# A change to a kernel

A Trainium2 kernel in Tile. Each change is traced through the code before it is run; then its result is given, and at the end why.

## The inputs

From the reference program:

~~~python
D_MODEL = 1024
BATCH = 1
SEQ = 512
DEPTH = 2
GRID_W = 64
NA_HEADS = 8
NA_HEAD_DIM = 64
NA_WIDTH = NA_HEADS * NA_HEAD_DIM
NA_ROWS = 8
NA_COLS = 16
Q_BLOCK_COLS = 16
KEY_BAND_COLS = Q_BLOCK_COLS + NA_COLS
N_COL_BLOCKS = GRID_W // Q_BLOCK_COLS
F_GROUPS = 4
F_GROUP_DIM = 128
F_WIDTH = F_GROUPS * F_GROUP_DIM
IN_COLS = 3 * NA_WIDTH + F_WIDTH + 2 * D_MODEL
D_FF = 2816
RMS_EPS = 1e-6
kernel_name = "hybrid_na_fnet_macaron_encoder"
_drawn_inputs = setup_inputs
def setup_inputs(seed: int = 0) -> dict:
    key = jax.random.key(seed)
    ks = jax.random.split(key, 20)
    L, D, F = DEPTH, D_MODEL, D_FF
    def w(k, shape, fan_in, mult=1.0):
        return jax.random.normal(k, shape, jnp.float32) * (mult * fan_in ** -0.5)
    def gain(k, shape):
        return 1.0 + 0.05 * jax.random.normal(k, shape, jnp.float32)
    return {
        "x": jax.random.normal(ks[0], (BATCH, SEQ, D), jnp.float32),
        "ffn1_norm": gain(ks[1], (L, D)),
        "ffn1_w_in": w(ks[2], (L, D, 2 * F), D),
        "ffn1_w_out": w(ks[3], (L, F, D), F),
        "mix_norm": gain(ks[4], (L, D)),
        "mix_w_in": w(ks[5], (L, D, IN_COLS), D),
        "mix_gate_bias": 0.1 * jax.random.normal(ks[6], (L, 2, D), jnp.float32),
        "na_rpb": 0.5 * jax.random.normal(ks[7], (L, NA_HEADS, 2 * NA_ROWS - 1, 2 * NA_COLS - 1), jnp.float32),
        "na_w_out": w(ks[8], (L, NA_WIDTH, D), NA_WIDTH),
        "f_w_out": w(ks[9], (L, F_WIDTH, D), F_WIDTH),
        "mix_w_o": w(ks[10], (L, D, D), D),
        "ffn2_norm": gain(ks[11], (L, D)),
        "ffn2_w_in": w(ks[12], (L, D, 2 * F), D),
        "ffn2_w_out": w(ks[13], (L, F, D), F),
        "final_norm": gain(ks[14], (D,)),
    }
def setup_inputs(seed=0):
    import zlib
    import numpy as np
    out = dict(_drawn_inputs(seed))
    spreads = {}
    factors = {'mix_gate_bias': 2.792}
    for name, (base, spread) in spreads.items():
        noise = np.random.default_rng([zlib.crc32(name.encode()), seed]).standard_normal(out[name].shape)
        drawn = base * np.exp(spread * noise) if base else spread * noise
        out[name] = __import__('jax').numpy.asarray(drawn.astype(out[name].dtype))
    for name, factor in factors.items():
        out[name] = (out[name] * factor).astype(out[name].dtype)
    return out
~~~

## The kernel

This version passes the check below. Parts that the changes do not touch are left out, as marked.

~~~python
from contextlib import ExitStack, nullcontext
import numpy as np
import concourse.bass as bass
import concourse.tile as tile
from concourse import mybir
from concourse._compat import with_exitstack
F32 = mybir.dt.float32
F32R = mybir.dt.float32r
BF16 = mybir.dt.bfloat16
I32 = mybir.dt.int32
AF = mybir.ActivationFunctionType
ALU = mybir.AluOpType
AX = mybir.AxisListType
P = 128
D = 1024
T = 512
L = 2
DT = D // P
TB = T // P
# ... lines 20 to 26 left out
AHEAD = 2
# ... lines 28 to 33 left out
def _granules():
    names, at = [], {}
    def put(*key):
        at[key] = len(names)
        names.append(key)
# ... lines 39 to 77 left out
):
    nc = tc.nc
    V, S, G, PE = nc.vector, nc.scalar, nc.gpsimd, nc.tensor
# ... lines 81 to 83 left out
    wp = ctx.enter_context(tc.tile_pool(name="wp", bufs=1))
    kp = ctx.enter_context(tc.tile_pool(name="kp", bufs=1))
    pp = ctx.enter_context(tc.tile_pool(name="pp", bufs=8, space=bass.MemoryType.PSUM))
# ... lines 87 to 91 left out
    def slot(dt=F32, s="k", shape=(4, 256)):
        return kp.tile([P, *shape], dt, tag="k", name=nm(s), bufs=23)
    def hilo(s):
        t = slot(F32R, s, (2, T))
        return t[:, 0, :], t[:, 1, :]
    def bank(s="ps"):
        return pp.tile([P, T], F32, tag="ps", name=nm(s))
    def pair(s="ps"):
        return [bank(s), bank(s)]
    x = cp.tile([P, TB, D], F32, tag="x", name="x")
# ... lines 102 to 106 left out
    warm = slot(BF16, "warm", (T,))
    V.memset(warm, 0.0)
    S.activation(warm[:, 0:1], ones, AF.Tanh)
# ... lines 110 to 112 left out
    class Raw:
        def __init__(self, key, n=1024, plus=None):
            self.key, self.n, self.plus, self.t = key, n, plus, None
        def load(self, parts=1):
            if self.t is None:
# ... lines 118 to 123 left out
    class Item:
# ... lines 125 to 135 left out
        def prep(self, nxt):
            n = self.raw.n
            hi = wp.tile([P, 1024], F32R, tag="whi", name=nm("whi"), bufs=3)[:, 0:n]
# ... lines 139 to 141 left out
            if self.neg:
                S.activation(hi, t, AF.Copy, scale=-1.0)
                self.last = V.scalar_tensor_tensor(lo, t, -1.0, hi.bitcast(F32), ALU.mult, ALU.subtract)
            else:
                for c in range(0, n, n // self.parts):
                    cs = slice(c, c + n // self.parts)
                    S.activation(hi[:, cs], t[:, cs], AF.Copy)
                    if nxt:
                        nxt.summed()
                    self.last = V.tensor_tensor(lo[:, cs], t[:, cs], hi[:, cs].bitcast(F32), ALU.subtract)
# ... lines 152 to 154 left out
    def stage_items():
        items, st = [], 0
        def add(*a, **k):
            items.append(Item(*a, stage=st, **k))
# ... lines 159 to 216 left out
    class Stream:
# ... lines 218 to 222 left out
        def fetch(self, to):
            n = len(self.items)
            while self.loaded < min(to, n) and self.items[self.loaded].stage <= self.stage:
                self.items[self.loaded].load()
                self.loaded += 1
        def prep(self, to):
            n = len(self.items)
            while self.prepped < min(to, n) and self.items[self.prepped].stage <= self.stage:
                self.fetch(self.prepped + self.depth)
                ahead = self.items[self.prepped + 1 : min(self.prepped + 2, self.loaded)]
                self.items[self.prepped].prep(ahead[0] if ahead else None)
# ... lines 234 to 239 left out
        def next(self, ahead=AHEAD):
            self.prep(self.pos + 1 + ahead)
            it = self.items[self.pos]
            self.pos += 1
            return it.out
    ws = Stream()
    raw_pool = [None]
    def mm3(ps, lh, ll, rh, rl, start, stop, again=False):
        PE.matmul(ps, lh, rh, start=start, stop=False, skip_group_check=again)
        PE.matmul(ps, lh, rl, start=False, stop=False, skip_group_check=again)
        PE.matmul(ps, ll, rh, start=False, stop=stop, skip_group_check=again)
    def split(hi, lo, src, scale=None):
        if scale is None:
            S.activation(hi, src, AF.Copy)
            V.tensor_tensor(lo, src, hi.bitcast(F32), ALU.subtract)
            return
        S.activation(hi, src, AF.Copy, scale=scale)
        V.scalar_tensor_tensor(lo, src, scale, hi.bitcast(F32), ALU.mult, ALU.subtract)
# ... lines 258 to 268 left out
    class Norm:
# ... lines 270 to 278 left out
        def squares(self, i, j, bs=(0, 1)):
            for tb in [2 * j + b for b in bs]:
                junk = sp.tile([P, T], BF16, tag="junk", name=nm("junk"), bufs=2)
                k = 4 * i + tb
                S.activation(junk, x[:, tb, i * T : (i + 1) * T], AF.Square, accum_out=self.ssq[:, k : k + 1])
        def tiles(self, i):
            if self.h[i] is None:
                self.h[i] = np_.tile([P, 4, T], F32R, tag="xh", name=nm("xh"), bufs=2)
                self.l[i] = np_.tile([P, 4, T], F32R, tag="xl", name=nm("xl"), bufs=2)
        def given(self, i, k, src):
            self.tiles(i)
            g = self.gain(4 * i + k)
            split(self.h[i][:, k, :], self.l[i][:, k, :], src, g)
            for j in range(2):
                if (i, j) not in self.raw:
                    self.raw[i, j] = slot(F32, "xr")
                V.tensor_scalar(self.raw[i, j][:, k, :], src[:, j * 256 : (j + 1) * 256], g, None, ALU.mult)
        def later(self, *quads):
            self.due += quads
        def settle(self):
            while self.due:
                self.quad(*self.due.pop(0))
        def quad(self, i, j):
            self.quad_high(i, j)()
        def quad_high(self, i, j):
# ... lines 304 to 306 left out
            raw = self.raw[i, j] = slot(F32, "xr")
            for k2 in range(2):
# ... lines 309 to 313 left out
                for k in range(2):
                    kt = 2 * k2 + k
                    S.activation(raw[:, kt, :], tr[:, k, :], AF.Copy, scale=self.gain(4 * i + kt))
            S.activation(hq, raw, AF.Copy)
            return lambda: V.tensor_tensor(lq, raw, hq.bitcast(F32), ALU.subtract)
# ... lines 319 to 321 left out
        def terms(self, tb):
            e, f = small("e", 1), small("ef", 1)
            V.tensor_scalar(e, self.ssq[:, tb : tb + 1], 1.0 / D, EPS, ALU.mult, ALU.add)
            V.tensor_scalar(f, e, -0.5, None, ALU.mult)
            return e, f
        def inverse(self, tb, e, f):
            b = self.ssq[:, 4 + tb : 5 + tb]
            q, mh, r, t = small("sq", 1), small("mh", 1), small("inv", 1), small("rt", 1)
            self.inv[tb] = r
            S.activation(q, b, AF.Sqrt, scale=1.0 / D, bias=e)
            yield
            V.tensor_scalar(mh, b, -0.5 / D, f, ALU.mult, ALU.add)
            V.reciprocal(r, q)
            yield
            V.tensor_scalar(t, r, r, mh, ALU.mult, ALU.mult)
            V.tensor_scalar(r, t, 1.5, r, ALU.add, ALU.mult)
            yield
        def inverses(self, a):
# ... lines 340 to 343 left out
            yield
            V.tensor_scalar(ms, ms, 1.0 / D, EPS, ALU.mult, ALU.add)
            S.activation(q, ms, AF.Sqrt)
            yield
            V.reciprocal(r, q)
            yield
            V.tensor_tensor(t, r, r, ALU.mult)
            yield
            V.scalar_tensor_tensor(t, t, -0.5, ms, ALU.mult, ALU.mult)
            yield
            V.scalar_tensor_tensor(r, t, 1.5, r, ALU.add, ALU.mult)
            yield
# ... lines 356 to 364 left out
        def rstd_steps(self):
# ... lines 366 to 369 left out
            S.activation(q, ms, AF.Sqrt)
            yield
# ... lines 372 to 375 left out
            yield
# ... lines 377 to 381 left out
        def spread(self, R):
# ... lines 383 to 385 left out
            src = bass.AP(tensor=row.tensor, offset=row.offset, ap=[[0, P], [1, T]])
            G.dma_start(out=R, in_=src)
    def late_low(parts, again=False):
        for ps, lh, ll, rh, _, start, _ in parts:
            PE.matmul(ps, lh, rh, start=start, stop=False, skip_group_check=again)
            PE.matmul(ps, ll, rh, start=False, stop=False, skip_group_check=again)
        for ps, lh, _, _, rl, _, stop in parts:
            PE.matmul(ps, lh, rl, start=False, stop=stop, skip_group_check=again)
    def product(ps, acts, kts, start, stop=True, again=False, hook=None, by_block=False, ahead=AHEAD):
        h, l, off = acts
        n = (len(kts) + 1) // 2
        def granule(i, w, b):
            res = []
            for k, kt in enumerate(kts[2 * i : 2 * i + 2]):
                c, z = slice(off + b * P, off + (b + 1) * P), slice(k * T, (k + 1) * T)
                res.append((
# ... lines 402 to 405 left out
        if by_block:
            w = [ws.next() for _ in range(n)]
# ... lines 408 to 411 left out
        for i in range(n):
            w = ws.next(AHEAD if i < n - 1 else ahead)
# ... lines 414 to 420 left out
    def product_T(ps, acts, start):
        h, l, off = acts
        c = slice(off, off + 256)
        wh, wl = ws.next()
        for part in range(2):
            for m in range(2):
                to = ps[:, m * 256 : (m + 1) * 256]
                for k in range(4):
                    z = slice(k * 256 + m * P, k * 256 + (m + 1) * P)
                    if part:
                        PE.matmul(to, wl[:, z], h[:, k, c], start=False, stop=k == 3, skip_group_check=True)
                    else:
                        one = start and m == 0 and k == 0
                        PE.matmul(to, wh[:, z], h[:, k, c], start=one, stop=False, skip_group_check=True)
                        PE.matmul(to, wh[:, z], l[:, k, c], start=False, stop=False, skip_group_check=True)
# ... lines 436 to 438 left out
    def parts(src, s):
        h, l = slot(F32R, s + "h"), slot(F32R, s + "l")
        split(h, l, src)
        return h, l, 0
    K4 = list(range(4))
    def snap(ps):
        t = slot(F32, "sn", (2, T))
        for b in range(2):
            S.activation(t[:, b, :], ps[b], AF.Copy)
        return t
    def less(ps, t):
        for b in range(2):
            res = V.tensor_tensor(t[:, b, :], ps[b], t[:, b, :], ALU.subtract)
        return res
    def combos(norm, t4):
# ... lines 454 to 459 left out
        def combine(m):
            p, a, b, op = {
                5: ((0, 0), (0, 0), (0, 1), ALU.subtract),
                7: ((0, 1), (0, 1), (1, 1), ALU.subtract),
                6: ((0, 0), (1, 1), (0, 0), ALU.add),
                4: ((1, 0), (1, 0), (0, 0), ALU.subtract),
            }[m]
            V.tensor_tensor(raw[p], raw[a], raw[b], op)
            yield
            if m != 4 or not t4:
                acts[m] = (slot(F32R, f"t{m}h"), slot(F32R, f"t{m}l"), 0)
            h, l, _ = acts[m]
            S.activation(h, raw[p], AF.Copy)
            yield
            V.tensor_tensor(l, raw[p], h.bitcast(F32), ALU.subtract)
            yield
        return acts, combine
    def stage_ffn(norm, nxt, late):
        hx, lx = norm.h, norm.l
        at = {}
        def at_tile(h, j, c):
            if (h, j, c) not in at:
                at[h, j, c] = slot(F32, "at")
            return at[h, j, c]
        def to_at(a, j, f0, n):
            for q in range(0, n, 2):
# ... lines 486 to 491 left out
                if places[1] == (h, c, i + 1):
                    S.activation(at_tile(h, j, c)[:, i : i + 2, :], tr, AF.Copy)
                else:
                    for k, (h, c, i) in enumerate(places):
                        S.activation(at_tile(h, j, c)[:, i, :], tr[:, k, :], AF.Copy)
# ... lines 497 to 500 left out
        def plain(kt, w, kk, js):
            wh, wl = w
            c = slice(kk * T, (kk + 1) * T)
            i, k = divmod(kt, 4)
            parts = []
            for j in js:
                for b in range(2):
                    t = slice((2 * j + b) * P, (2 * j + b + 1) * P)
                    parts.append((pcl[j][b], hx[i][:, k, t], lx[i][:, k, t], wh[:, c], wl[:, c], kt == 0, kt == DT - 1))
# ... lines 510 to 514 left out
        if first:
            for g in range(2):
                w = ws.next()
                for kk in range(2):
                    plain(2 * g + kk, w, kk, (0, 1))
            w2 = [ws.next(), ws.next()]
# ... lines 521 to 524 left out
            with tc.manual_schedule(engines={mybir.EngineType.DVE, mybir.EngineType.Activation}):
                b11, b12, b21, b22 = raw[0, 0], raw[0, 1], raw[1, 0], raw[1, 1]
                V.tensor_tensor(b11, b11, b12, ALU.subtract)
                V.tensor_tensor(b12, b12, b22, ALU.subtract)
# ... lines 529 to 533 left out
                V.tensor_tensor(b21, b21, b22, ALU.subtract)
                acts[6] = parts(b22, "t2")
                ws.prep(ws.pos + 3)
# ... lines 537 to 540 left out
        def plain_out():
            for j in range(2):
                th = slot(F32, "th", (2, 256))
                for b in range(2):
                    c = 2 * j + b
                    S.activation(th[:, b, :], pcl[j][b][:, 0:256], AF.Tanh, scale=norm.rh[:, c : c + 1])
# ... lines 547 to 551 left out
                late_at.append((th, j, 0, 2))
        def settle_at():
            while late_at:
                to_at(*late_at.pop(0))
        def gate(g, j):
            th = slot(F32, "th", (2, T))
            for b in range(2):
                c = 2 * j + b
                S.activation(th[:, b, :], g[:, b, :], AF.Tanh, scale=norm.rh[:, c : c + 1])
# ... lines 561 to 568 left out
        def hl(src, c, s):
            n = len(CHUNK[0][c])
            h, l = slot(F32R, s + "h"), slot(F32R, s + "l")
            split(h[:, 0:n, :], l[:, 0:n, :], src)
# ... lines 573 to 576 left out
        def update(ps, i, j, sign, bs=(0, 1)):
# ... lines 578 to 581 left out
        for c in range(3):
            steps.append((1, c, lambda c=c: part(0, 0, c)))
        for c in range(3):
            steps.append((2, c, lambda c=c: part(1, 0, c)))
        for c in range(3):
            steps.append((5, c, lambda c=c: comb(part(0, 0, c), part(0, 0, c), part(0, 1, c), ALU.subtract)))
            steps.append((6, c, lambda c=c: comb(part(0, 0, c), part(0, 0, c), part(1, 1, c), ALU.add)))
            steps.append((7, c, lambda c=c: comb(part(0, 1, c), part(0, 1, c), part(1, 1, c), ALU.subtract)))
            steps.append((3, c, lambda c=c: part(1, 1, c)))
        for c in range(3):
            steps.append((4, c, lambda c=c: comb(part(1, 0, c), part(1, 0, c), part(0, 0, c), ALU.subtract)))
# ... lines 593 to 610 left out
        def half_gate(g, j):
            r = R[:, j * 256 : (j + 1) * 256].unsqueeze(1).to_broadcast([P, 2, 256])
            th = slot(F32, "th", (2, 256))
            V.tensor_tensor(g, g, r, ALU.mult)
            S.activation(th, g, AF.Tanh, scale=0.5)
            V.scalar_tensor_tensor(g, th, 1.0, g, ALU.add, ALU.mult)
            return r
        def half_times(g, r, u, to, j):
            V.tensor_tensor(to, u, r, ALU.mult)
            V.tensor_tensor(at_tile(0, j, 0)[:, 0:2, :], g, to, ALU.mult)
        def first_block():
            f0 = 2
            def snap_T(ps):
                t = slot(F32, "sn", (2, 256))
                S.activation(t, ps.rearrange("p (m t) -> p m t", m=2), AF.Copy)
                return t
            def less_T(ps, t):
                V.tensor_tensor(t, ps.rearrange("p (m t) -> p m t", m=2), t, ALU.subtract)
# ... lines 629 to 632 left out
            if len(norm.due) == 2:
                norm.quad(*norm.due.pop(0))
# ... lines 635 to 639 left out
            sb = snap(pb)
# ... lines 641 to 660 left out
            less(pa, sb)
# ... lines 662 to 666 left out
            times(z2, [sb[:, 0, :], sb[:, 1, :]], 1)
# ... lines 668 to 675 left out
            late_at.extend([(z2, 1, f0, 4), (z1, 0, f0, 4)])
        if not first:
            R = slot(F32, "R", (2, T))[:, 0, :]
            first_block()
        for jb in range(0 if first else 1, NB):
            f0 = 2 + 4 * jb
            if first and jb == 0:
                with tc.manual_schedule(engines={mybir.EngineType.DVE, mybir.EngineType.Activation}):
# ... lines 684 to 692 left out
                    sb = snap(pb)
                    norm.rstd()
            else:
                pa, pb, s1, sb = two(jb)
# ... lines 697 to 706 left out
            less(pa, sb)
# ... lines 708 to 710 left out
            times(z2, [sb[:, 0, :], sb[:, 1, :]], 1)
# ... lines 712 to 717 left out
        if late or nxt.mix:
            tc.keep_in_program_order(S.activation(small("sq", 1), ones, AF.Sqrt))
        ps = {}
        for i, (m, c, _) in enumerate(steps):
# ... lines 722 to 727 left out
            if m == 4 and c == 0 and nxt.mix:
                make(i + 2)
                ws.finish_stage()
                swap_pools(1)
            product(
                ps[key], made.pop(i), list(range(len(CHUNK[0][c]))), c == 0 and m in (1, 2, 3, 5, 7), c == 2,
# ... lines 734 to 750 left out
            if m == 4 and c == 0 and late:
                gf[0] = slot(F32, "gf", (D,))
# ... lines 753 to 774 left out
            elif late:
                with (
                    tc.issue_after(ws.items[-1].last.ins),
                    tc.manual_schedule(engines={mybir.EngineType.DVE, mybir.EngineType.Activation}),
                ):
                    ready = nxt.inverses(2)
                    next(ready)
                    gained(2, 0)
                    next(ready)
# ... lines 784 to 786 left out
                    scaled(nxt, 2)
                    update(ps[7], 1, 0, 1, (0,))
                    nxt.squares(1, 0, (0,))
                    root = [nxt.inverse(b, *nxt.terms(b)) for b in range(2)]
                    next(root[0])
                    gained(3, 0)
                    gained(3, 1)
                    scaled(nxt, 3)
                    update(ps[7], 1, 0, 1, (1,))
                    nxt.squares(1, 0, (1,))
                    next(root[1])
                    next(root[0])
                    gained(0, 0)
                    next(root[0])
                    gained(0, 1)
                    scaled(nxt, 0)
                    next(root[1])
                    next(root[1])
# ... lines 805 to 813 left out
    def half(tb, i=None):
        c = slice(0, D) if i is None else slice(i * T, (i + 1) * T)
        return ob[tb][:, c], x[:, tb, c], gf[0][:, c], out[:, tb, c]
    def gained(tb, i):
        if tb not in ob:
            ob[tb] = slot(F32, "o", (D,))
        o_, v, g, _ = half(tb, i)
        V.tensor_tensor(o_, v, g, ALU.mult)
    def scaled(norm, tb):
        o_, _, _, to = half(tb)
        S.activation(o_, o_, AF.Copy, scale=norm.inv[tb])
        nc.sync.dma_start(out=to, in_=o_)
    def whole(norm, tb, i):
        if tb not in ob:
            ob[tb] = slot(F32, "o", (D,))
        o_, v, g, to = half(tb, i)
        V.scalar_tensor_tensor(o_, v, norm.inv[tb], g, ALU.mult, ALU.mult)
        nc.sync.dma_start(out=to, in_=o_)
    def stage_mixer(l, norm, nxt):
# ... lines 833 to 842 left out
        def constants():
            for _ in range(2):
                dfs.append(hilo("dft"))
            rt = slot(F32, "rot", (2, T))
            for hl in range(2):
                for c in range(2):
                    tc.keep_in_program_order(G.dma_start(out=dfs[c][hl], in_=dft[hl, c]))
                src = bass.AP(tensor=rot.tensor, offset=rot.offset + hl * T, ap=[[0, P], [1, T]])
                rots.append(rt[:, hl, :])
                tc.keep_in_program_order(G.dma_start(out=rots[hl], in_=src))
        def proj_T(scale, ahead=AHEAD):
            ps = bank()
            wh, wl = ws.next(ahead)
            for kt in range(DT):
                c = slice(kt * P, (kt + 1) * P)
                mm3(ps, wh[:, c], wl[:, c], *xs[kt], kt == 0, kt == DT - 1)
            def out():
                t = tmp(s="q")
                V.tensor_tensor(t, ps, R, ALU.mult)
                hi, lo = hilo("q")
                if scale is None:
                    S.activation(hi, t, AF.Copy)
                else:
                    S.activation(hi, t, AF.Copy, scale=scale)
                def rest():
                    if scale is None:
                        V.tensor_tensor(lo, t, hi.bitcast(F32), ALU.subtract)
                    else:
                        V.scalar_tensor_tensor(lo, t, scale, hi.bitcast(F32), ALU.mult, ALU.subtract)
# ... lines 872 to 877 stand in the diff
            steps = {m: combine(m) for m in (5, 6, 7, 4)}
            def step(m, n=1):
                for _ in range(n):
                    next(steps[m])
            step(5)
            def t1():
                step(5, 2)
                norm.squares(1, 0)
            pa = pair("A")
            product(pa, acts[1], K4, True, hook=t1)
            root = norm.rstd_steps()
            next(root)
            ws.items[ws.prepped + 1].summed()
            next(root)
            norm.spread(R)
            ws.prep(ws.pos + 3)
            low10 = norm.quad_high(*norm.due.pop(0))
            s1 = snap(pa)
            norm.low01()
            step(6, 2)
            pb = pair("B")
            product(pb, acts[5], K4, True, hook=low10)
            sb = snap(pb)
            S.activation(small("sq", 1), ones, AF.Exp)
# ... lines 902 to 913 left out
            q1 = proj_T(DH**-0.5)
            k0 = k0()
            less(pc, s1)
            k[0] = k0()
            product(pb, acts[3], K4, False, again=True)
            q1 = q1()
            less(pb, s2)
            uh, ul = slot(F32R, "uh", (2, T)), slot(F32R, "ul", (2, T))
            S.activation(uh, s2, AF.Copy)
            q[1] = q1()
            norm.flip()
            product(pa, acts[7], K4, False, again=True, hook=lambda: V.tensor_tensor(ul, s2, uh.bitcast(F32), ALU.subtract))
            constants()
            S.activation(mir, mirror, AF.Copy)
            flipped = []
            for c in range(2):
                pm = bank()
                PE.matmul(pm, mir, uh[:, 1 - c, :], start=True, stop=False)
                PE.matmul(pm, mir, ul[:, 1 - c, :], start=False, stop=True)
                t = tmp(s="uf")
                S.activation(t, pm, AF.Copy, scale=norm.rflip[:, c : c + 1])
                flipped.append(t)
            less(pa, sb)
            k1 = proj_T(None)
            us, rest = [[], []], []
            for c in range(2):
                for op in (ALU.add, ALU.subtract):
                    w = tmp(s="ue")
                    V.scalar_tensor_tensor(w, s1[:, c, :], norm.r[:, c : c + 1], flipped[c], ALU.mult, op)
                    hi, lo = hilo("u")
                    S.activation(hi, w, AF.Copy)
                    us[c].append((hi, lo))
                    rest.append((lo, w, hi))
                    if len(rest) > 1:
                        l_, w_, h_ = rest.pop(0)
                        V.tensor_tensor(l_, w_, h_.bitcast(F32), ALU.subtract)
            product(pa, acts[4], K4, False, again=True)
            ws.depth = FETCH
            return us, rest[0], k1, [pa[0], pa[1], sb[:, 0, :], sb[:, 1, :]]
        def four_pos(g):
            ps = bank()
            gs = slice(g * P, (g + 1) * P)
            for par in range(2):
                cs = slice(par * 256, (par + 1) * 256)
                for c in range(2):
                    uh, ul = u[c][par]
                    dh, dl = dfs[c]
                    mm3(ps[:, cs], uh[:, gs], ul[:, gs], dh[:, cs], dl[:, cs], c == 0, c == 1)
            return ps
        def rotated(ps, hook=None):
            m1, m2, b_ = tmp(s="m1"), tmp(s="m2"), tmp(s="bt")
            V.tensor_tensor(m1, ps, rots[0], ALU.mult)
            V.tensor_tensor(m2, ps, rots[1], ALU.mult)
            if hook:
                hook()
            V.tensor_tensor(b_[:, 0:256], m1[:, 0:256], m2[:, 256:512], ALU.add)
            V.tensor_tensor(b_[:, 256:512], m1[:, 256:512], m2[:, 0:256], ALU.subtract)
            return b_
        def high_of(t, s):
            hi, lo = hilo(s)
            S.activation(hi, t, AF.Copy)
            def low_of():
                V.tensor_tensor(lo, t, hi.bitcast(F32), ALU.subtract)
                return hi, lo
            return low_of
        def four_ch(b):
            bh, bl = b
            p1, p2 = bank(), bank()
            mm3(p1[:, 0:258], ch[:, 0, 0, :], ch[:, 0, 1, :], bh[:, 0:258], bl[:, 0:258], True, True)
            mm3(p2[:, 0:256], ch[:, 1, 0, :], ch[:, 1, 1, :], bh[:, 256:512], bl[:, 256:512], True, True)
            return p1, p2
        def four_q(p2):
            qs = tmp(s="fq")
            V.memset(qs[:, 0:1], 0.0)
            S.activation(qs[:, 1:256], p2[:, 1:256], AF.Copy)
            return qs
        def four_y(p1, qs):
            y = tmp(s="fy")
            V.tensor_tensor(y[:, 0:256], p1[:, 0:256], qs[:, 0:256], ALU.subtract)
# ... lines 993 to 995 left out
        def four_high(y):
            hi, lo = hilo("y")
            yv = y.rearrange("p (r b c) -> p b r c", r=8, b=8)
            hv = hi.rearrange("p (b r c) -> p b r c", b=8, r=8)
            S.activation(hv, yv, AF.Copy)
            def low_of():
                V.tensor_tensor(lo.rearrange("p (b r c) -> p b r c", b=8, r=8), yv, hv.bitcast(F32), ALU.subtract)
# ... lines 1003 to 1005 left out
        def bias_for(hp):
            bms[hp] = []
            for e in range(2):
                res = mp.tile([P, 3, 256], F32, tag="bm", name=nm("bm"), bufs=4)
                nc.sync.dma_start(out=res, in_=bias_in[(l * NH + 2 * hp + e)])
                bms[hp].append(res)
        def att_scores(i):
            hp, pr = divmod(i, 2)
            (qh, ql), (kh, kl) = q[hp], k[hp]
            ps = [bank(), bank()]
            for jj in range(2):
                j = 2 * pr + jj
                ks = slice(BAND[j] * 64, BAND[j] * 64 + 256)
                qs = slice(j * P, (j + 1) * P)
                for i, (a, b) in enumerate(((qh, kh), (qh, kl), (ql, kh))):
                    for e in range(2):
                        r = slice(64 * e, 64 * e + 64)
                        PE.matmul(
                            ps[e][:, jj * 256 : (jj + 1) * 256], a[r, qs], b[r, ks], start=i == 0, stop=i == 2
                        )
            return ps
        class Probs:
# ... lines 1028 to 1032 left out
            def maxes(self, e):
                hp, pr = divmod(self.i, 2)
                for jj in range(2):
                    c, z = slice(jj * 256, (jj + 1) * 256), 2 * e + jj
                    V.tensor_tensor_reduce(
                        self.s[e][:, c], self.ps[e][:, c], bms[hp][e][:, pr + jj, :], -1.0, -NEG, ALU.add, ALU.min,
                        self.nmx[:, z : z + 1],
                    )
            def exps(self, e):
                for jj in range(2):
                    c, z = slice(jj * 256, (jj + 1) * 256), 2 * e + jj
                    t = self.s[e][:, c]
                    S.activation(t, t, AF.Exp, scale=-1.0, bias=self.nmx[:, z : z + 1], accum_out=self.sm[:, z : z + 1])
            def inverse(self, e):
                V.reciprocal(self.rs[:, 2 * e : 2 * e + 2], self.sm[:, 2 * e : 2 * e + 2])
            def scaled(self, e):
                for jj in range(2):
                    c, z = slice(jj * 256, (jj + 1) * 256), 2 * e + jj
                    S.activation(self.s[e][:, c], self.s[e][:, c], AF.Copy, scale=self.rs[:, z : z + 1])
        def att_probs(i, ps):
            p_ = Probs(i, ps)
            for e in range(2):
                p_.maxes(e)
            for e in range(2):
                p_.exps(e)
                p_.inverse(e)
            for e in range(2):
                p_.scaled(e)
            return p_.s
        def transposed(s_):
            res = []
            for jj in range(2):
                pt = bank()
                for e in range(2):
                    for c in range(2):
                        PE.transpose(
                            pt[:, (2 * c + e) * P : (2 * c + e + 1) * P],
                            s_[e][:, jj * 256 + c * P : jj * 256 + (c + 1) * P], ident,
                        )
                res.append(pt)
            return res
        def att_trans(s_):
            res = []
            for pt in transposed(s_):
                hi, lo = hilo("p")
                with tc.high_priority():
# ... lines 1079 to 1085 stand in the diff
            for jj in range(2):
                ph, pl = p_[jj]
                for c in range(2):
# ... lines 1089 to 1094 stand in the diff
                r = slice(64 * e, 64 * e + 64)
                split(oh[r], ol[r], pv[r, :, e, :])
# ... lines 1097 to 1103 stand in the diff
                    pt_[i] = att_trans(sc.pop(i))
            if hp < 4:
                ps = [att_scores(i) for i in (2 * hp, 2 * hp + 1)]
                for i, p in zip((2 * hp, 2 * hp + 1), ps):
                    sc[i] = att_probs(i, p)
        def rows_of(src, tb, w, kts=range(4), ps=None):
            ps = bank() if ps is None else ps
            t = slice(tb * P, (tb + 1) * P)
            for kt in kts:
                h_, l_ = src[kt]
                wh, wl = w[kt // 2]
                c = slice((kt % 2) * T, (kt % 2 + 1) * T)
# ... lines 1116 to 1125 stand in the diff
                        two = [rows_of(src, b, w, (0, 1, 2)) for b in range(2)]
                ps = rows_of(src, tb, w, (3,), two[tb]) if ahead and tb < 2 else rows_of(src, tb, w)
                S.activation(to[i, tb // 2][:, tb % 2, :], ps, AF.Copy)
                yield
        def gate_block(i, bias, acts, after):
            r = norm.r
            def arg(src, which, j):
                t = src if src is not None else slot(F32, "ga", (2, T))
                for b in range(2):
                    c = 2 * j + b
                    V.scalar_tensor_tensor(
                        t[:, b, :], pa[b] if src is None else t[:, b, :], r[:, c : c + 1],
                        bias[which][:, i * T : (i + 1) * T], ALU.mult, ALU.add,
                    )
                S.activation(t, t, AF.Tanh, scale=0.5)
                return t
            def gated(t, y):
                V.scalar_tensor_tensor(y, t, 1.0, y, ALU.add, ALU.mult)
            done = []
            def both(j):
                if j in done and (i, j) in ns:
                    V.tensor_tensor(fs[i, j], fs[i, j], ns[i, j], ALU.add)
                done.append(j)
            def with_f(t, j):
                gated(t, fs[i, j])
# ... lines 1151 to 1158 left out
            for m in ORDER:
# ... lines 1160 to 1163 left out
                elif m == 5:
                    pb = pair("B")
                    product(pb, acts[5], K4, True)
                    sb = snap(pb)
# ... lines 1168 to 1176 left out
                elif m == 7:
                    product(pa, acts[7], K4, False, again=True)
                    less(pa, sb)
                    with_f(arg(sb, 1, 1), 1)
                elif m == 3:
                    product(pb, acts[3], K4, False, again=True)
                    less(pb, s2)
                    with_n(arg(s2, 0, 1), 1)
                else:
                    product(pa, acts[4], K4, False, again=True)
                    with_f(arg(None, 1, 0), 0)
                if m in after:
                    after[m]()
            return ga if (i, 0) not in ns else [fs[i, 0], fs[i, 1]]
        def merge(i, ga, w, j):
            for b in range(2):
                ps = rows_of(o, 2 * j + b, w)
                g = ga[j][:, b, :]
                V.scalar_tensor_tensor(g, g, 1.0, ps, ALU.add, ALU.mult)
            V.tensor_tensor(ga[j], ga[j], fs[i, j], ALU.add)
        mq = {}
        def to_channels(i, ga, j):
            mq[i, j] = slot(F32, "mq")
            for q in range(2):
                tr = bank("tr").rearrange("p (a b) -> p a b", a=2)
                for k in range(2):
                    for b in range(2):
                        d = (2 * q + k) * P
                        PE.transpose(tr[:, k, b * P : (b + 1) * P], ga[j][:, b, d : d + P], ident)
# ... lines 1206 to 1245 stand in the diff
                p0.maxes(0)
                p0.maxes(1)
                p0.exps(0)
                p1.maxes(0)
                p0.inverse(0)
                p0.exps(1)
                p1.maxes(1)
                p0.inverse(1)
# ... lines 1254 to 1261 stand in the diff
                    nc.sync.dma_start(out=t[0:64].bitcast(F32), in_=vt[s][64:128].bitcast(F32))
                    nc.sync.dma_start(out=t[64:128].bitcast(F32), in_=vt[s + 1][0:64].bitcast(F32))
                    vs.append(t)
                bias_for(1)
                f0, f1 = four_ch(b_[0]), four_ch(b_[1])
                g0, g1 = four_q(f0[1]), four_q(f1[1])
                k2 = k2()
                y0 = four_y(f0[0], g0)
                p1.exps(0)
                p1.exps(1)
                y1 = four_y(f1[0], g1)
                y0 = four_high(y0)
                y1 = four_high(y1)
                fp = [four_pos(2), four_pos(3)]
                def inverses():
                    p1.inverse(0)
                    p1.inverse(1)
                bt = [rotated(fp[0], inverses)]
                p1.scaled(0)
                p1.scaled(1)
                q3 = proj_T(DH**-0.5, 0)
                bh = [high_of(bt[0], "b")]
                bt.append(rotated(fp[1]))
                ts = transposed(p0.s) + transposed(p1.s)
                bh.append(high_of(bt[1], "b"))
                q3 = q3()
                ws.prep(ws.pos + 1)
                ph = [high_of(t, "p") for t in ts]
                ph = [h() for h in ph]
                pt_ = {0: ph[0:2], 1: ph[2:4]}
                p2, p3 = [Probs(i, att_scores(i)) for i in (2, 3)]
                k3 = proj_T(None, 1)
                p2.maxes(0)
                p2.maxes(1)
                p2.exps(0)
                p2.exps(1)
                b_ = [bh[0]()]
                p3.maxes(0)
                p2.inverse(0)
                p2.inverse(1)
                p3.maxes(1)
                b_.append(bh[1]())
                p2.scaled(0)
                p2.scaled(1)
                yf += [y0(), y1()]
                f0, f1 = four_ch(b_[0]), four_ch(b_[1])
                g0, g1 = four_q(f0[1]), four_q(f1[1])
                k3 = k3()
                y0 = four_y(f0[0], g0)
# ... lines 1311 to 1333 stand in the diff
        f_some(1)
        B = {(i, j): [z[i].bitcast(F32)[:, :, j * 256 : (j + 1) * 256] for z in (hx, lx)] for i in range(2) for j in range(2)}
        def minus(p, q, s):
            t = [slot(F32, s), slot(F32, s)]
            for z in range(2):
                V.tensor_tensor(t[z], p[z], q[z], ALU.subtract)
                yield t
            V.tensor_tensor(t[0], t[0], t[1], ALU.add)
            yield t
        att_next(3)
        f_some(2)
        att_outs(2)
        f_some(1)
        first = minus(B[0, 0], B[0, 1], "t1")
        next(first)
        att_next(4)
        swap_pools(0)
        next(first)
        f_some(1)
        att_outs(3)
        t12, _ = next(first)
        ws.prep(ws.pos + 2)
        bias = []
        for which in range(2):
            b_ = slot(F32, "gb", (D,))
            src = bass.AP(tensor=gbias.tensor, offset=gbias.offset + (2 * l + which) * D, ap=[[0, P], [1, D]])
            nc.sync.dma_start(out=b_, in_=src)
            bias.append(b_)
        acts = {1: (hx[0], lx[0], 0), 2: (hx[1], lx[1], 0), 3: (hx[1], lx[1], 256), 4: (hx[0], lx[0], 256)}
        def high(src, s):
            h = slot(F32R, s + "h")
            S.activation(h, src, AF.Copy)
            return h
        def low(h, src, s):
            l_ = slot(F32R, s + "l")
            V.tensor_tensor(l_, src, h.bitcast(F32), ALU.subtract)
            return h, l_, 0
        with tc.manual_schedule(engines={mybir.EngineType.DVE, mybir.EngineType.Activation}):
            h1 = high(t12, "t1")
            ws.prep(ws.pos + 3)
            third = minus(B[0, 1], B[1, 1], "t3")
            next(third)
# ... lines 1376 to 1379 left out
            next(third)
            acts[6] = low(h2, t12, "t2")
            w = [ws.next(), ws.next()]
        for _ in fill(o, ns, 0, w):
            pass
        def behind_weights():
            return tc.issue_after(ws.items[ws.prepped - 1].last.ins)
        def third_parts():
            with behind_weights():
                t3, _ = next(third)
                h3 = high(t3, "t3")
                acts[7] = low(h3, t3, "t3")
        def fourth():
            with behind_weights():
                V.tensor_tensor(t12, B[1, 0][0], t12, ALU.subtract)
# ... lines 1395 to 1400 left out
        a5 = combo(m00, m00, m01, ALU.subtract, "m5")
        w = [ws.next(), ws.next()]
        merge(1, ga1, w, 1)
        merge(1, ga1, w, 0)
        pa = pair("wA")
        product(pa, a1, K4, True, hook=lambda: to_channels(1, ga1, 1))
# ... lines 1407 to 1415 left out
        V.tensor_tensor(m01, m01, m11, ALU.subtract)
# ... lines 1417 to 1420 left out
        with tc.manual_schedule(engines={mybir.EngineType.PE}):
            with tc.manual_schedule(engines={mybir.EngineType.DVE}):
                put(pc, 0, 0, 1, (0,))
                product(pa, a6, K4, False, again=True, ahead=1)
# ... lines 1425 to 1427 left out
                a4 = combo(m10, m10, m00, ALU.subtract, "m4")
# ... lines 1429 to 1435 left out
        product(pa, a4, K4, False, again=True, hook=lambda: nxt.quad(0, 1))
# ... lines 1437 to 1439 left out
    def put(ps, i, j, sign, bs=(0, 1)):
# ... lines 1441 to 1447 left out
    def mix_raw(n):
        return slot(F32, "raw", (1024,))
    scope_pool = [None]
    def swap_pools(kind, fetch=True):
# ... lines 1452 to 1461 left out
        if fetch:
            ws.enter(ws.stage + 1)
    S.dma_start(out=gn, in_=gains)
    swap_pools(0, False)
    norm = Norm(0)
    with tc.manual_schedule(engines={mybir.EngineType.SP}):
        for kts in ((0,), (1,), (2, 3), (4, 5), (6, 7)):
            src = slot(F32, "xt", (2, T))[:, 0 : len(kts), :]
            nc.sync.dma_start(out=src, in_=xtr[:, kts[0] : kts[-1] + 1, :])
            ws.fetch(kts[-1] // 2 + 1)
            for k, kt in enumerate(kts):
                norm.given(*divmod(kt, 4), src[:, k, :])
        ws.fetch(6)
        for tb in range(TB):
            nc.sync.dma_start(out=x[:, tb, :], in_=xin[:, tb, :])
        nc.sync.dma_start(out=idents, in_=ident_in)
        ws.fetch(10)
# ... lines 1479 to 1481 left out
        norm, nxt = nxt, Norm(3 * l + 2)
        stage_mixer(l, norm, nxt)
        norm, nxt = nxt, Norm(3 * l + 3)
        stage_ffn(norm, nxt, l == L - 1)
        norm = nxt
# ... lines 1487 to 1495 left out
def _weights(g):
    wst = np.zeros((len(GRAN), P, 1024), np.float32)
    for l in range(L):
        for w in (1, 2):
# ... lines 1500 to 1510 left out
            for j in range(NB):
                c0 = 256 + T * j
                for i in range(2):
                    k1, k2 = (2 * i, 2 * i + 1), (4 + 2 * i, 5 + 2 * i)
                    for q, m, k in (("a", gate, k1), ("b", gate, k2), ("c", up, k1), ("d", up, k2)):
# ... lines 1516 to 1527 left out
        def four(name, i, w1, c1, w2, c2):
            for z in range(2):
                k1, k2 = (2 * z, 2 * z + 1), (4 + 2 * z, 5 + 2 * z)
                for q, m, c, k in (("a", w1, c1, k1), ("b", w1, c1, k2), ("c", w2, c2, k1), ("d", w2, c2, k2)):
# ... lines 1532 to 1576 left out
def kernel(**inputs):
    import concourse.bacc as _bacc
    from concourse.bass_utils import run_bass_kernel_spmd as _run
# ... lines 1580 to 1582 left out
    xin = np.ascontiguousarray(xp.reshape(TB, P, D).transpose(1, 0, 2))
# ... lines 1584 to 1597 left out
    o = nc.dram_tensor("out_0_dram", (P, TB, D), F32, kind="ExternalOutput").ap()
# ... lines 1599 to 1604 left out
~~~

## The check

Each version is built for the chip and then run in the instruction-level simulator with its race detector on. The run must end, and the outputs must be finite and agree with the reference within bounds. A version can fail by a data race, a semaphore race, a deadlock, NaN or inf, wrong values, a read of memory that it has not written, or a refusal by the build. The simulator fills memory that was never written with NaN and refuses most reads of bytes that still belong to an earlier tile. Tile gives a tile its slot at its first write; tiles of one tag take their slots in the order in which the code first writes them, while other ready work may be reordered; a deadlock over slots is found when the kernel is built. The race detector takes semaphore waits and drains, with what follows from them, as order. Queue order serves between TensorE's matmuls and transposes, except in the row-tile case below; on another engine it does not order a compute instruction's write after an earlier compute instruction's read, whatever the distance. It also counts as data races, when nothing orders them, two engines on one PSUM bank and 32-partition quadrant, reads included; two matmuls from different row tiles of one tiling mode into one bank and quadrant; and two Pool instructions in which different Q7 cores both read or both write the same 16 partitions, the cores being counted from each operand's start partition. A wait on an engine's compute instruction covers its earlier compute instructions. Most reads of SBUF or PSUM bytes last written under another tensor's name are refused, padding included.

## Change 1, to the kernel above

~~~diff
--- before.py
+++ after.py
@@ -872,6 +872,14 @@
                     return hi, lo
                 return rest
             return out
+        vt = [None] * TB
+        def v_high(b, src):
+            vt[b] = slot(F32R, "v", (2, T))
+            S.activation(vt[b][:, 0, :], src, AF.Copy, scale=norm.r[:, b : b + 1])
+        def v_low(b, src):
+            V.scalar_tensor_tensor(
+                vt[b][:, 1, :], src, norm.r[:, b : b + 1], vt[b][:, 0, :].bitcast(F32), ALU.mult, ALU.subtract
+            )
         def proj_UV():
             acts, combine = combos(norm, None)
             ws.depth = 8
@@ -1079,7 +1087,7 @@
                     split(hi, lo, pt)
                 res.append((hi, lo))
             return res
-        def att_out(i, p_):
+        def att_pv(i, p_):
             hp, pr = divmod(i, 2)
             po = bank()
             hs = slice(hp * P, (hp + 1) * P)
@@ -1089,6 +1097,9 @@
                     vh, vl = vch[BAND[2 * pr + jj] + 2 * c]
                     cs = slice(c * 256, (c + 1) * 256)
                     mm3(po[:, jj * 256 : jj * 256 + 256], vh[:, hs], vl[:, hs], ph[:, cs], pl[:, cs], c == 0, c == 1)
+            return po
+        def att_split(i, po):
+            hp, pr = divmod(i, 2)
             pv = po.rearrange("p (a e q) -> p a e q", a=2, e=2)
             oh, ol = [z[:, pr * 256 : pr * 256 + 256].rearrange("p (a q) -> p a q", a=2) for z in o[hp]]
             for e in range(2):
@@ -1097,7 +1108,7 @@
         def att_outs(hp):
             o.append(hilo("o"))
             for i in (2 * hp, 2 * hp + 1):
-                att_out(i, pt_.pop(i))
+                att_split(i, att_pv(i, pt_.pop(i)))
         def att_next(hp):
             if hp:
                 for i in (2 * hp - 2, 2 * hp - 1):
@@ -1116,10 +1127,10 @@
                 mm3(ps, h_[:, t], l_[:, t], wh[:, c], wl[:, c], kt == 0, kt == 3)
             return ps
         fs, ns = {}, {}
-        def fill(src, to, i, w=None):
-            ahead = w is not None
+        def fill(src, to, i, w=None, tbs=range(TB)):
+            ahead = src is o
             w = w or [ws.next(), ws.next()]
-            for tb in range(TB):
+            for tb in tbs:
                 if tb % 2 == 0:
                     to[i, tb // 2] = slot(F32, "fs", (2, T))
                     if ahead and tb == 0:
@@ -1206,40 +1217,40 @@
                 S.activation(mq[i, j][:, 2 * q : 2 * q + 2, :], tr, AF.Copy)
         yf = []
         def f_rows():
-            for i in range(2):
-                yield from fill(yf, fs, i)
+            yield from fill(yf, fs, 0, first_f, range(1, TB))
+            yield from fill(yf, fs, 1)
+        def f_mm():
+            first_f.extend([ws.next(), ws.next()])
+            ps = rows_of(yf, 0, first_f)
+            def copied():
+                fs[0, 0] = slot(F32, "fs", (2, T))
+                S.activation(fs[0, 0][:, 0, :], ps, AF.Copy)
+            return copied
+        first_f = []
         f_fill = f_rows()
         def f_some(n):
             for _ in range(n):
                 next(f_fill)
-        vt = [None] * 4
         with tc.manual_schedule(engines={mybir.EngineType.DVE, mybir.EngineType.Activation}):
             u, (ul_, uw, uh_), k1, vsrc = proj_UV()
-            def v_high(b):
-                vt[b] = slot(F32R, "v", (2, T))
-                S.activation(vt[b][:, 0, :], vsrc[b], AF.Copy, scale=norm.r[:, b : b + 1])
-            def v_low(b):
-                V.scalar_tensor_tensor(
-                    vt[b][:, 1, :], vsrc[b], norm.r[:, b : b + 1], vt[b][:, 0, :].bitcast(F32), ALU.mult, ALU.subtract
-                )
             with tc.manual_schedule(engines={mybir.EngineType.PE}):
                 V.tensor_tensor(ul_, uw, uh_.bitcast(F32), ALU.subtract)
                 fp = [four_pos(0), four_pos(1)]
                 bias_for(0)
-                v_high(0)
-                v_high(1)
+                v_high(0, vsrc[0])
+                v_high(1, vsrc[1])
+                v_high(2, vsrc[2])
+                v_high(3, vsrc[3])
                 k1 = k1()
                 bt = [rotated(fp[0])]
-                v_high(2)
-                v_high(3)
                 bh = [high_of(bt[0], "b")]
                 bt.append(rotated(fp[1]))
                 bh.append(high_of(bt[1], "b"))
                 k[1] = k1()
                 b_ = [bh[0](), bh[1]()]
                 q2 = proj_T(DH**-0.5)
-                v_low(0)
-                v_low(1)
+                v_low(0, vsrc[0])
+                v_low(1, vsrc[1])
                 p0, p1 = [Probs(i, att_scores(i)) for i in range(2)]
                 q2 = q2()
                 k2 = proj_T(None, 1)
@@ -1254,8 +1265,8 @@
                 p0.scaled(0)
                 p0.scaled(1)
                 q[2] = q2()
-                v_low(2)
-                v_low(3)
+                v_low(2, vsrc[2])
+                v_low(3, vsrc[3])
                 vs = []
                 for s in range(3):
                     t = slot(F32R, "vs", (2, T))
@@ -1311,23 +1322,32 @@
                 p3.exps(0)
                 y1 = four_y(f1[0], g1)
                 y0 = four_high(y0)
+                p3.inverse(0)
                 yf.append(y0())
+                p3.exps(1)
                 y1 = four_high(y1)
-                p3.exps(1)
+                p3.inverse(1)
                 yf.append(y1())
+                p3.scaled(0)
+                p3.scaled(1)
                 k[2] = k2()
                 q[3] = q3()
-                p3.inverse(0)
-                p3.inverse(1)
-                p3.scaled(0)
-                p3.scaled(1)
                 k[3] = k3()
-                sc = {2: p2.s, 3: p3.s}
                 vch = {i: (t[:, 0, :], t[:, 1, :]) for i, t in ((0, vt[0]), (1, vs[0]), (2, vt[1]), (3, vs[1]), (4, vt[2]), (5, vs[2]), (6, vt[3]))}
-        bias_for(2)
-        att_outs(0)
-        f_some(1)
-        att_next(2)
+                bias_for(2)
+                o.append(hilo("o"))
+                po = [att_pv(i, pt_.pop(i)) for i in range(2)]
+                f_row = f_mm()
+                att_split(0, po[0])
+                ts = transposed(p2.s) + transposed(p3.s)
+                ph = [high_of(t, "p") for t in ts[0:2]]
+                pt_[2] = [h() for h in ph]
+                att_split(1, po[1])
+                ph = [high_of(t, "p") for t in ts[2:4]]
+                pt_[3] = [h() for h in ph]
+                f_row()
+                ps = [att_scores(i) for i in (4, 5)]
+        sc = {i: att_probs(i, z) for i, z in zip((4, 5), ps)}
         bias_for(3)
         f_some(2)
         att_outs(1)
~~~

### Trace

1. The hunks, in order.
- Hunk 1: `vt`, `v_high`, `v_low` move above `proj_UV` and take `src`. They use tag "k" slots for `vt` and read `norm.r`.
- Hunks 2 to 4: `att_out` becomes `att_pv` (one PSUM bank `po`, matmuls) and `att_split` (reads `po`, writes `o[hp]`). `att_outs` calls both.
- Hunk 5: `fill` gains `tbs`, and `ahead` becomes `src is o`.
- Hunk 6: `f_rows` starts at row block 1 with `first_f`. `f_mm` draws two weight items, computes row block 0 and returns the copy. `v_high(2)` and `v_high(3)` move before `k1()`; `v_low` takes its source.
- Hunk 7: only the `v_low` arguments.
- Hunk 8: `p3.inverse` and `p3.scaled` move up. The manual block grows by `bias_for(2)`, `att_pv` twice, `f_mm`, `att_split` twice, four transposed banks, `high_of`, `f_row()` and `att_scores` for 4 and 5. `att_probs` follows it.

2. Hunk 1 and the moved `v_high`: are the sources written? `vsrc` is `[pa[0], pa[1], sb[:, 0, :], sb[:, 1, :]]`, all returned by `proj_UV`. `vt[b]` is written high by ScalarE, then low by VectorE from the same source. Both engines may read PSUM, and the outputs are SBUF. ScalarE frees `pa` no later than before. The low half still reads `vsrc[0]` in its old place. This closes.

3. Split of `att_out`: does `hp` reach both halves? Each begins with its own `divmod(i, 2)`. For i=0, hp=0 and pr=0; for i=1, hp=0 and pr=1, so `o[0]` is written in columns 0:256 and 256:512. `o.append(hilo("o"))` precedes both. In `att_outs(1)`, hp=1 appends the next entry, which matches. `pt_[0]` and `pt_[1]` come from the first transposes. Values agree.

4. `fill`: previously `w is not None` selected the two-block lead. Now `first_f` is passed for `yf`, and `src is o` is False there, so plain `rows_of` runs. With `tbs` 1,2,3, tb=1 writes `fs[0, 0][:, 1, :]`, whose tile `copied()` created; tb=2 creates `fs[0, 1]`. `first_f` is filled before the generator's first `next`, and the generator body is lazy. `yf` has four entries before `f_mm`. Indices close.

5. `p3` order: exps(0), inverse(0), exps(1), inverse(1), scaled both. Each inverse reads only the sums of its own e. Then `transposed(p2.s) + transposed(p3.s)` reads scaled data. `sc` now begins with keys 4 and 5, and `att_next(3)` pops 2*3-2=4 and 5. The old hp=2 step is fully replaced by the explicit `pt_[2]`, `pt_[3]` and scores. Correct.

6. PSUM in the new tail, assuming all earlier banks are emptied (the q, k, four-channel and score banks have readers earlier in the block). First writes: `po[0]`, `po[1]` make 2; the f row makes 3; four transposes make 7; four score banks make 11, against `bufs=8`. So the second score bank needs `po[0]` released, and the next two need later releases. `po[0]` is released only by `att_split(0, po[0])`, whose `split` begins with `S.activation(hi, src, AF.Copy)`. That is legal if ScalarE reaches it.

7. What stands before `att_split(0)` on ScalarE inside the manual block? `f_mm` executes `first_f.extend([ws.next(), ws.next()])`, with default `AHEAD = 2`. Let k3's item be K. `k3 = proj_T(None, 1)` leaves pos at K+1 with K+1 prepared. The first `next` calls `prep(pos + 3)` with pos=K+1, preparing through K+3. The second has pos=K+2 and calls `prep(K+5)`, preparing K+4 as well. So K+4 is prepared before `rows_of(yf, 0, first_f)`.

8. Where does K+4 go? `hi = wp.tile(... tag="whi", bufs=3)` means K+1, K+2 and K+3 hold the three slots and K+4 needs that of K+1. K+1 is `first_f[0]`. Its readers are row block 0 in `f_mm` and row blocks 1, 2 and 3 of `f_rows`, through `w[kt // 2]`. Those three are issued by `f_some(2)` and `f_some(1)`, after the block. Thus the `S.activation(hi...)` of K+4 must follow matmuls that the program writes later.

9. Could the stage limit hold K+4 back? `prep` skips items whose stage exceeds the current one. The four f items are K+1 to K+4. The i=1 fill draws its two in the later `f_some(2)` before `att_outs(2)`, which precedes `swap_pools(0)`, the visible stage entry. An item drawn there must have stage no higher than the current one. Hence the limit does not stop K+4. The left-out item list is consistent with this through the passing order of draws.

10. Why did the old placement work? There both draws happened outside the manual block, after `att_outs(0)`. K+4's preparation could wait while other ScalarE work, including the row copies, went ahead, and the matmuls of blocks 0 to 3 could then release K+1. The new placement puts ScalarE, VectorE and TensorE in written order.

11. Could the later row-block matmuls be lifted ahead of the block's tail? Their PSUM tiles have tag "ps" and are first written after the four score banks in code. Tiles of one tag take slots in that order. The second score bank needs `po[0]`, released by `att_split(0)`, which stands behind K+4's activation in the manual ScalarE order. The circle is: K+4 high copy → release of K+1 → row blocks 1 to 3 → their banks → score banks → release of `po[0]` → `att_split(0)` → K+4 high copy. Nothing in it depends on timing.

12. Is there another user that could free a bank? The f row's bank waits for `f_row()`, and the transpose banks for `high_of`; both are behind the same ScalarE copy. Seven banks are held, only one score bank fits, and row block 1 cannot obtain one.

13. SBUF "k" slots: `att_pv` frees the four old p slots before the four new ones, as before; the total depends on left-out prefetch depth. No finding is drawn there.

14. Weighing: indices, sources and values hold. The certain fault is the slot circle of steps 7 to 12, met when the kernel is built. The forecast is a deadlock over slots, with the remaining doubt in the left-out item list and stream lines.

Verdict before the run: it deadlocks (chance of passing: 12 in 100).

### Result

The version deadlocked.

~~~text
DeadlockException: Deadlock detected!
Tile whi_775_3960 (needed by I-3962, InstActivation from kernel.py::148) is waiting for a slot of tag 'whi' of pool 'wp' (bufs=3); all of that tag's slots are held by whi_752_3818, whi_771_3952, whi_773_3956.
Tile ps_788_4020 (needed by I-4022, InstMatmult from kernel.py::1031) is waiting for a slot of tag 'ps' of pool 'pp' (bufs=8); all of that tag's slots are held by ps_769_3926, ps_770_3939, ps_777_3964, ps_778_3981, ps_779_3986, ps_780_3991, ps_781_3996, ps_787_4019.
If the tiles on a line above must be live at the same time, raise bufs= for their tag or give some of them another tag.
  line 1619, in kernel: with tile.TileContext(nc) as tc:
~~~

## Trying a fix

Steps 7 to 12 found this circle. `whi_775_3960` is K+4, waiting while K+1 to K+3 hold all three `whi` slots; `ps_788_4020` is the second score bank. The second draw in `f_mm` needs a lead of one, which stops preparation at K+3.

~~~diff
--- before.py
+++ after.py
@@ -1221,5 +1221,5 @@
             yield from fill(yf, fs, 1)
         def f_mm():
-            first_f.extend([ws.next(), ws.next()])
+            first_f.extend([ws.next(), ws.next(1)])
             ps = rows_of(yf, 0, first_f)
             def copied():
~~~

`ws.next(1)` at position K+2 calls `prep(K+4)`, which ends with K+3. K+4 is then first written by the draws of the second fill, after row blocks 1 to 3 in code, so `att_split(0, po[0])` can release its bank. The reduced lead adds no tile. The main doubt is the 23 slots of tag `k`, not countable here, which the first deadlock may have hidden at the new `p` halves. Chance of passing: 66 in 100.

The patched version passed the check.

The run confirms that the shorter lead in `ws.next(1)` removes the circle, and that the 23 slots of tag `k`, left open in the forecast, suffice in the built order. The patched version was not run on a chip. The patch cures the fault and keeps every move of the change. It gives up only the preparation of K+4 ahead of row block 0. The message also offers a higher `bufs=` for `whi` or `ps`; that was not tried: the eight slots of `ps` already take all 8 banks of PSUM, and the printed lines do not show whether there is room for more of `whi`.

## Why change 1 failed

The deciding rule is Tile's: a tile takes its slot at its first write, and tiles of one tag are first written in code order. The manual block also holds ScalarE to written order. In the base kernel both draws stood outside that block, so other ScalarE work could pass the waiting copy and row blocks 1 to 3 could get banks and release K+1.

On a chip. The build stops while the instructions are being ordered, so no program exists and nothing reaches a chip.

The trace in hindsight. Steps 7 and 8 decided the case, and a recount gives the same: the first draw reaches K+3, the second K+4, and three `whi` slots are full. Steps 6 and 11 hold as well: 2 + 1 + 4 banks plus one score bank make eight, and the second score bank has to wait.

Three doubts are settled. Step 6 assumed that earlier banks were emptied; the eight holders listed fit the new tail. Step 9 argued around the left-out item list that the stage limit does not hold K+4 back; the message shows its tile requested. Step 13 drew no finding on the "k" slots; the patched version keeps all the tiles of that tag that the change writes, and it built and passed. Its passing run also bears out steps 2 to 5 on sources, values and indices, since the patch leaves those lines alone apart from the lead of one draw.

To carry over. When a weight draw moves into a block with fixed engine order while its remaining readers stay after the block, count the tiles prepared by `pos + 1 + ahead` against the tag's `bufs`. Then check whether those readers' own PSUM banks wait on work written behind the extra preparation.
